# Two-layer hybrid of gated delta-rule and sliding-window attention with FFNs

A Trainium2 kernel in Tile, and a series of changes to it. Each change is traced through the code, then its result is given.

The kernel keeps 256 token rows in the constant tile `x` and runs FFN, mixer, FFN for two layers; the mixer is a gated delta rule in layer 0 and sliding-window attention in layer 1, and a final norm is stored. Weights arrive by DMA, most of them into `raw`, are split into F32R high and low parts, and `mm3` issues three TensorE matmuls per product into the PSUM tags `psA` and `psB`. ScalarE runs activations and PSUM copies, VectorE runs elementwise and recurrence arithmetic, and GpSimd builds masks, powers and products in SBUF. The generators held by `Ticker` interleave post-processing of earlier heads with later projections. Semaphores come from tracked tile dependencies, and rotating buffers of each tag order slot reuse.

## The inputs

The reference program's inputs, by name, type and shape:

~~~text
x: float32 [1, 256, 1024]
ffn1_norm: float32 [2, 1024]
ffn1_w_gu: float32 [2, 1024, 5632]
ffn1_w_down: float32 [2, 2816, 1024]
mix_norm: float32 [2, 1024]
ffn2_norm: float32 [2, 1024]
ffn2_w_gu: float32 [2, 1024, 5632]
ffn2_w_down: float32 [2, 2816, 1024]
a_w_in: float32 [1, 1024, 4112]
a_w_conv: float32 [1, 4, 3072]
a_A_log: float32 [1, 8]
a_dt_bias: float32 [1, 8]
a_out_norm: float32 [1, 128]
a_w_out: float32 [1, 1024, 1024]
b_w_in: float32 [1, 1024, 1536]
b_b_in: float32 [1, 1536]
b_sinks: float32 [1, 16]
b_w_out: float32 [1, 1024, 1024]
b_b_out: float32 [1, 1024]
final_norm: float32 [1024]
~~~

## The kernel

This version passes the check below.

~~~python
import math
from contextlib import ExitStack
import concourse.bass as bass
import concourse.tile as tile
from concourse import mybir
from concourse.masks import make_identity
from concourse._compat import with_exitstack
F32 = mybir.dt.float32
F32R = mybir.dt.float32r
AF = mybir.ActivationFunctionType
ALU = mybir.AluOpType
AX = mybir.AxisListType
P = 128
D = 1024
T = 256
NT = T // P
KT = D // P
DFF = 2816
NFF = DFF // P
EPS = 1e-6
H = 8
TAPS = 4
LEVELS = (2, 4, 8, 16)
BH = 16
BKV = 4
HD = 64
NEG = -1.0e30
TAIL = 5
class Ticker:
    def __init__(self):
        self.active = []
    def add(self, *gens):
        self.active.extend(gens)
    def tick(self):
        for gen in list(self.active):
            if next(gen, StopIteration) is StopIteration:
                self.active.remove(gen)
    def drain(self):
        while self.active:
            self.tick()
class Norm:
    def __init__(self, kern, wrow):
        self.k = kern
        self.w = kern.n4([P, D], "nw")
        kern.nc.scalar.dma_start(out=self.w, in_=wrow.partition_broadcast(P))
        self.hh = self.hl = None
    def rows(self, t):
        k, nc = self.k, self.k.nc
        ss = k.small([P, 2], "ss", 4)
        xn = k.n4([P, D], "xn")
        halves = [slice(0, 512), slice(512, 1024)]
        for n, s in enumerate(halves):
            nc.scalar.activation(xn[:, s], k.x[:, t, s], AF.Square, scale=D ** -0.5, accum_out=ss[:, n:n + 1])
        v = k.small([P, 1], "var", 4)
        nc.vector.tensor_scalar(v, ss[:, 1:2], ss[:, 0:1], EPS, op0=ALU.add, op1=ALU.add)
        r = k.small([P, 1], "rst", 4)
        nc.gpsimd.tensor_tensor(out=r, in0=v, in1=k.mhalf[:, 0:1], op=ALU.pow)
        for s in halves:
            nc.vector.scalar_tensor_tensor(
                out=xn[:, s], in0=k.x[:, t, s], scalar=r, in1=self.w[:, s], op0=ALU.mult, op1=ALU.mult)
            yield xn, s
    def tile(self, t):
        k, nc = self.k, self.k.nc
        if self.hh is None:
            self.hh = k.big([P, KT, T], "hh", F32R)
            self.hl = k.big([P, KT, T], "hl", F32R)
        for q, (xn, s) in enumerate(self.rows(t)):
            ps = k.psB("psT")
            for i in range(4):
                nc.tensor.transpose(ps[:, i * P:(i + 1) * P], xn[:, s.start + i * P:s.start + (i + 1) * P], k.ident)
            pv = ps.rearrange("p (k c) -> p k c", k=4)
            oh = self.hh[:, 4 * q:4 * q + 4, t * P:(t + 1) * P]
            nc.scalar.copy(oh, pv)
            nc.vector.tensor_sub(self.hl[:, 4 * q:4 * q + 4, t * P:(t + 1) * P], pv, oh.bitcast(F32))
    def store(self, t, out):
        for xn, s in self.rows(t):
            self.k.nc.sync.dma_start(out=out[t * P:(t + 1) * P, s], in_=xn[:, s])
class Kern:
    def __init__(self, ctx, tc):
        self.tc = tc
        self.nc = tc.nc
        self.cp = ctx.enter_context(tc.tile_pool(name="const", bufs=1))
        self.wp = ctx.enter_context(tc.tile_pool(name="wts", bufs=5))
        self.bp = ctx.enter_context(tc.tile_pool(name="big", bufs=11))
        self.sp = ctx.enter_context(tc.tile_pool(name="small", bufs=2))
        self.pp = ctx.enter_context(
            tc.tile_pool(name="ps", bufs=4, space=bass.MemoryType.PSUM)
        )
        self.consts()
    def const(self, shape, name, dt=F32):
        return self.cp.tile(shape, dt, tag=name, name=name)
    def big(self, shape, name, dt=F32):
        return self.bp.tile(shape, dt, tag="big", name=name)
    def small(self, shape, name, bufs=2, dt=F32):
        return self.sp.tile(shape, dt, tag=name, name=name, bufs=bufs)
    def s4(self, shape, name, dt=F32):
        return self.sp.tile(shape, dt, tag="s4", name=name, bufs=4)
    def n4(self, shape, name):
        return self.sp.tile(shape, F32, tag="n4", name=name, bufs=3)
    def c2(self, shape, name):
        return self.sp.tile(shape, F32, tag="c2", name=name, bufs=3)
    def c1(self, shape, name):
        return self.sp.tile(shape, F32, tag="c1", name=name, bufs=5)
    def y1(self, shape, name):
        return self.sp.tile(shape, F32, tag="y1", name=name, bufs=6)
    def psA(self, name):
        return self.pp.tile([P, 512], F32, tag="psA", name=name)
    def psB(self, name):
        return self.pp.tile([P, 512], F32, tag="psB", name=name)
    def select(self, v, pattern, base, cm, fill=0.0):
        self.nc.gpsimd.affine_select(
            out=v, in_=v, pattern=pattern, compare_op=ALU.is_ge, fill=fill,
            base=base, channel_multiplier=cm,
        )
    def consts(self):
        nc = self.nc
        self.ident = self.const([P, P], "ident")
        make_identity(nc, self.ident)
        self.ones = self.const([P, P], "ones")
        nc.gpsimd.memset(self.ones, 1.0)
        self.mhalf = self.const([P, 16], "mhalf")
        nc.gpsimd.memset(self.mhalf, -0.5)
        self.phalf = self.const([P, 8], "phalf")
        nc.gpsimd.memset(self.phalf, 0.5)
    def row_bc(self, src, n, name):
        t = self.small([P, n], name, 1)
        self.nc.scalar.dma_start(out=t, in_=src.partition_broadcast(P))
        return t
    def split(self, src, hi, lo, shape, eng=None):
        nc = self.nc
        raw = self.wp.tile(shape, F32, tag="raw", name="raw", bufs=4)
        nc.sync.dma_start(out=raw, in_=src)
        nc.scalar.copy(hi, raw)
        (eng or nc.vector).tensor_tensor(out=lo, in0=raw, in1=hi.bitcast(F32), op=ALU.subtract)
    def wpiece(self, src, a, b, eng=None, pool=None):
        if pool is None:
            hi = self.wp.tile([P, a, b], F32R, tag="whi", name="whi")
            lo = self.wp.tile([P, a, b], F32R, tag="wlo", name="wlo")
        else:
            hi, lo = pool([P, a, b], "xhi", F32R), pool([P, a, b], "xlo", F32R)
        self.split(src, hi, lo, [P, a, b], eng)
        return hi, lo
    def wcols(self, w, c0, npool=0):
        src = w[:, c0:c0 + 256].rearrange("(k p) f -> p k f", p=P)
        pieces = [self.wpiece(src[:, 4 * i:4 * i + 4, :], 4, 256,
                              eng=self.nc.gpsimd if i >= 2 - npool else None) for i in range(2)]
        return lambda k, cs: tuple(a[:, k % 4, cs] for a in pieces[k // 4])
    def wrow(self, w, k, pool=None):
        hi, lo = self.wpiece(w[k * P:(k + 1) * P, :].unsqueeze(1), 1, D, pool=pool)
        return hi[:, 0, :], lo[:, 0, :]
    def wrow2(self, w, k):
        hi = self.big([P, 2, 1, D], "whi2", F32R)
        lo = self.big([P, 2, 1, D], "wlo2", F32R)
        out = []
        for i in range(2):
            self.split(w[(k + i) * P:(k + i + 1) * P, :].unsqueeze(1), hi[:, i], lo[:, i], [P, 1, D])
            out.append((hi[:, i, 0, :], lo[:, i, 0, :]))
        return out
    def mm3(self, out, lh, ll, rh, rl, start, stop):
        nc = self.nc
        nc.tensor.matmul(out, lhsT=lh, rhs=rh, start=start, stop=False)
        nc.tensor.matmul(out, lhsT=lh, rhs=rl, start=False, stop=False)
        nc.tensor.matmul(out, lhsT=ll, rhs=rh, start=False, stop=stop)
    def proj_T(self, out, w, f, nrm):
        fs = slice(f * P, (f + 1) * P)
        for k in range(KT):
            wh, wl = w(k, fs)
            self.mm3(out, wh, wl, nrm.hh[:, k, :], nrm.hl[:, k, :], k == 0, k == KT - 1)
    def proj_N(self, out, w, t, nrm):
        ts = slice(t * P, (t + 1) * P)
        for k in range(KT):
            wh, wl = w(k, slice(0, 256))
            self.mm3(out, nrm.hh[:, k, ts], nrm.hl[:, k, ts], wh, wl, k == 0, k == KT - 1)
    def ffn(self, nrm, w_gu, w_down, after):
        nc = self.nc
        ah = [self.big([P, 8, T], "ah", F32R) for _ in range(3)]
        al = [self.big([P, 8, T], "al", F32R) for _ in range(3)]
        def glu(pg, pu):
            sg = self.c1([P, T], "sg")
            nc.scalar.activation(sg, pg[:, :T], AF.Silu)
            a = self.c1([P, T], "act")
            nc.vector.tensor_mul(a, sg, pu[:, :T])
            return a
        for c in range(DFF // 256):
            wg = self.wcols(w_gu, c * 256)
            wu = self.wcols(w_gu, DFF + c * 256)
            for f in range(2):
                pg, pu = self.psA("pg"), self.psA("pu")
                if c == 0:
                    self.proj_N(pg[:, :T], wg, f, nrm)
                    self.proj_N(pu[:, :T], wu, f, nrm)
                    a = glu(pg, pu)
                    pt = self.psB("pat")
                    for i in range(2):
                        nc.tensor.transpose(pt[:, i * P:(i + 1) * P], a[:, i * P:(i + 1) * P], self.ident)
                    pv = pt[:, :T].rearrange("p (i c) -> p i c", i=2)
                    oh = ah[0][:, 0:2, f * P:(f + 1) * P]
                    nc.scalar.copy(oh, pv)
                    nc.vector.tensor_sub(al[0][:, 0:2, f * P:(f + 1) * P], pv, oh.bitcast(F32))
                else:
                    self.proj_T(pg[:, :T], wg, f, nrm)
                    self.proj_T(pu[:, :T], wu, f, nrm)
                    a = glu(pg, pu)
                    ff = 2 * c + f
                    oh = ah[ff // 8][:, ff % 8, :]
                    nc.gpsimd.tensor_scalar(oh, a, 1.0, None, op0=ALU.mult)
                    nc.vector.tensor_sub(al[ff // 8][:, ff % 8, :], a, oh.bitcast(F32))
        acc = [[self.psB("acc") for n in range(2)] for t in range(NT)]
        dw = {}
        def part(ff, t, n):
            ts = slice(t * P, (t + 1) * P)
            ns = slice(n * 512, (n + 1) * 512)
            dh, dl = dw[ff]
            self.mm3(acc[t][n], ah[ff // 8][:, ff % 8, ts], al[ff // 8][:, ff % 8, ts],
                     dh[:, ns], dl[:, ns], ff == 0, ff == NFF - 1)
        for ff in range(NFF):
            dw[ff] = self.wrow(w_down, ff, pool=self.s4 if ff >= NFF - 2 else None)
            if ff < NFF - TAIL:
                for t in range(NT):
                    for n in range(2):
                        part(ff, t, n)
        for t in range(NT):
            for n in range(2):
                for ff in range(NFF - TAIL, NFF):
                    part(ff, t, n)
                xs = self.x[:, t, n * 512:(n + 1) * 512]
                nc.vector.scalar_tensor_tensor(
                    out=xs, in0=acc[t][n], scalar=0.5, in1=xs, op0=ALU.mult, op1=ALU.add)
            after(t)
    def out_weights(self, w_out):
        ws = [self.wrow(w_out, k) for k in range(4)]
        return ws + self.wrow2(w_out, 4) + self.wrow2(w_out, 6)
    def out_part(self, acc, oh, ol, ws, t, n, ks):
        ts = slice(t * P, (t + 1) * P)
        ns = slice(n * 512, (n + 1) * 512)
        for k in ks:
            wh, wl = ws[k]
            self.mm3(acc, oh[:, k, ts], ol[:, k, ts], wh[:, ns], wl[:, ns], k == 0, k == KT - 1)
    def out_add(self, acc, t, n):
        xs = self.x[:, t, n * 512:(n + 1) * 512]
        self.nc.vector.tensor_add(xs, xs, acc)
    def gdn_masks(self):
        nc = self.nc
        def mk(name, shape=None):
            t = self.const(shape or [P, P], name)
            nc.gpsimd.memset(t, 1.0)
            return t
        tri = mk("tri")
        self.select(tri, [[1, P]], 0, -1)
        mid = self.const([P, P], "mid")
        nc.gpsimd.tensor_scalar(mid[0:64], tri[0:64], -1.0, None, op0=ALU.add)
        nc.gpsimd.tensor_scalar(mid[64:P], tri[64:P], 0.0, None, op0=ALU.add)
        suf = mk("suf")
        self.select(suf, [[-1, P]], -1, 1)
        s32 = mk("s32")
        self.select(s32, [[1, P]], -1, -1)
        v = s32.rearrange("p (c f) -> p c f", c=4)
        self.select(v, [[-32, 4], [0, 32]], 0, 1)
        lv = {}
        for s in LEVELS:
            m = mk(f"lv{s}")
            v = m.rearrange("p (n h f) -> p n h f", h=2, f=s)
            nc.gpsimd.memset(v[:, :, 1, :], 0.0)
            n = P // (2 * s)
            self.select(v[:, :, 0, :], [[-2 * s, n], [0, s]], -s, 1)
            self.select(v[:, :, 0, :], [[2 * s, n], [0, s]], 2 * s - 1, -1)
            lv[s] = m
        ip = self.const([P, 32], "ip")
        nc.gpsimd.tensor_tensor(out=ip, in0=self.ident[:, 0:32], in1=self.ident[:, 32:64], op=ALU.add)
        for b in range(2, 4):
            nc.gpsimd.tensor_tensor(out=ip, in0=ip, in1=self.ident[:, 32 * b:32 * b + 32], op=ALU.add)
        m1 = self.const([P, 16, 2], "m1")
        nc.gpsimd.memset(m1, 0.0)
        nc.gpsimd.tensor_scalar(m1[:, :, 1], ip.rearrange("p (n h) -> p n h", h=2)[:, :, 0], 1.0, None, op0=ALU.mult)
        m1 = m1.rearrange("p n h -> p (n h)")
        self.M = dict(tri=tri, mid=mid, suf=suf, s32=s32, lv=lv, m1=m1, ip=ip)
    def gdn_prep(self, w_in, w_conv, A_log, dt_bias, out_norm):
        nc = self.nc
        wab = self.s4([P, KT, P], "wab")
        nc.gpsimd.memset(wab, 0.0)
        nc.scalar.dma_start(out=wab[:, :, 0:2 * H],
                            in_=w_in[:, 4 * D:4 * D + 2 * H].rearrange("(k p) f -> p k f", p=P))
        wh = self.s4([P, KT, P], "wabh", F32R)
        wl = self.s4([P, KT, P], "wabl", F32R)
        nc.scalar.copy(wh, wab)
        nc.vector.tensor_sub(wl, wab, wh.bitcast(F32))
        alog = self.row_bc(A_log, H, "alog")
        dtb = self.row_bc(dt_bias, H, "dtb")
        expA = self.small([P, H], "expA", 1)
        nc.scalar.activation(expA, alog, AF.Exp)
        onb = self.row_bc(out_norm, P, "onb")
        wcr = self.c1([96, P], "wcr")
        nc.scalar.dma_start(out=wcr, in_=w_conv.rearrange("j (t c) -> (j t) c", c=P))
        pw = self.psA("pw")
        nc.tensor.transpose(pw[:, 0:96], wcr, self.ident[0:96, 0:96])
        wc = self.const([P, TAPS, 24], "wc")
        nc.scalar.copy(wc, pw[:, 0:96].rearrange("p (j t) -> p j t", j=TAPS))
        return wh, wl, expA, dtb, onb, wc
    def gdn_gates(self, nrm, wh, wl, expA, dtb, Dt, wq, res):
        nc = self.nc
        M = self.M
        sh = [P, NT, H]
        def tiny(name, shape=sh):
            return self.small(shape, name, 1)
        def bc(a):
            return a.unsqueeze(1).to_broadcast(sh)
        pab = self.psB("pab")
        for k in range(KT):
            self.mm3(pab[:, :T], wh[:, k, :], wl[:, k, :], nrm.hh[:, k, :], nrm.hl[:, k, :], k == 0, k == KT - 1)
        abT = self.c1([2 * H, T], "abT")
        nc.scalar.copy(abT, pab[0:2 * H, :T])
        yield
        pt = self.psB("pabt")
        for t in range(NT):
            nc.tensor.transpose(pt[:, t * 16:t * 16 + 16], abT[:, t * P:(t + 1) * P], self.ident[0:16, 0:16])
        ab = pt[:, 0:32].rearrange("p (t c) -> p t c", t=NT)
        beta = tiny("beta")
        nc.scalar.activation(beta, ab[:, :, 0:H], AF.Exp, scale=-1.0)
        a = tiny("ga")
        nc.vector.tensor_tensor(out=a, in0=ab[:, :, H:2 * H], in1=bc(dtb), op=ALU.add)
        na = tiny("gna")
        nc.vector.scalar_tensor_tensor(out=na, in0=a, scalar=-1.0, in1=a, op0=ALU.mult, op1=ALU.min)
        e = tiny("ge")
        nc.scalar.activation(e, na, AF.Exp)
        d = tiny("gd")
        nc.vector.tensor_scalar_add(d, e, 2.0)
        nc.vector.reciprocal(d, d)
        s = tiny("gs")
        nc.vector.tensor_mul(s, e, d)
        s2 = tiny("gs2")
        nc.vector.tensor_mul(s2, s, s)
        r = tiny("gr")
        nc.vector.tensor_scalar(r, s2, 1.0 / 15, 1.0 / 13, op0=ALU.mult, op1=ALU.add)
        for q in (11, 9, 7, 5, 3, 1):
            nc.vector.tensor_mul(r, r, s2)
            nc.vector.tensor_scalar_add(r, r, 1.0 / q)
        nc.vector.tensor_mul(r, r, s)
        nc.vector.tensor_scalar_max(a, a, 0.0)
        nc.vector.scalar_tensor_tensor(out=r, in0=r, scalar=2.0, in1=a, op0=ALU.mult, op1=ALU.add)
        gg = tiny("gg")
        nc.vector.scalar_tensor_tensor(out=gg, in0=r, scalar=-1.0, in1=bc(expA), op0=ALU.mult, op1=ALU.mult)
        nc.vector.tensor_scalar_add(beta, beta, 1.0)
        nc.vector.reciprocal(beta, beta)
        yield
        pc = self.psB("pcum")
        nc.tensor.matmul(pc[:, 0:16], lhsT=M["tri"], rhs=gg, start=True, stop=True)
        nc.tensor.matmul(pc[:, 16:32], lhsT=M["suf"], rhs=gg, start=True, stop=True)
        nc.tensor.matmul(pc[:, 32:48], lhsT=M["mid"], rhs=gg, start=True, stop=True)
        nc.tensor.matmul(pc[:, 48:64], lhsT=self.ones[0:64, :], rhs=gg[0:64], start=True, stop=True)
        gc = tiny("gcol", [P, 2, NT, H])
        nc.vector.tensor_copy(gc, pc[:, 32:64].rearrange("p (e t h) -> p e t h", e=2, t=NT))
        ee = tiny("gexp", [P, 2, NT, H])
        nc.scalar.activation(ee, pc[:, 0:32].rearrange("p (e t h) -> p e t h", e=2, t=NT), AF.Exp)
        res.update(beta=beta, eG=ee[:, 0], eS=ee[:, 1])
        for t in range(NT):
            tg = self.s4([P, H, P], "tg")
            nc.gpsimd.tensor_tensor(
                out=tg, in0=M["mid"].unsqueeze(1).to_broadcast([P, H, P]),
                in1=gg[:, t, :].unsqueeze(2).to_broadcast([P, H, P]), op=ALU.mult)
            yield
            for hf in range(2):
                hs = slice(4 * hf, 4 * hf + 4)
                pr = self.psB("pR")
                nc.tensor.matmul(pr, lhsT=self.ones, rhs=tg[:, hs, :], start=True, stop=True)
                prv = pr.rearrange("p (h c) -> p h c", h=4)
                for i in range(4):
                    h = 4 * hf + i
                    nc.scalar.activation(Dt[:, t, h, :], prv[:, i, :], AF.Relu, scale=-1.0, bias=gc[:, 0, t, h:h + 1])
                    if t:
                        nc.scalar.activation(wq[:, 0, h, :], prv[:, i, :], AF.Exp, bias=gc[:, 1, t, h:h + 1])
                nc.scalar.activation(Dt[:, t, hs, :], Dt[:, t, hs, :], AF.Exp, scale=-1.0)
                self.select(Dt[:, t, hs, :], [[0, 4], [1, P]], 0, -1)
    def gdn(self, nrm, prep, w_in, w_out, after):
        nc = self.nc
        M = self.M
        wabh, wabl, expA, dtb, onb, wc = prep
        sh = [P, NT, H]
        def tiny(name):
            return self.small(sh, name, 1)
        tk = Ticker()
        Dt = self.big([P, NT, H, P], "Dt")
        zs = self.big([P, NT, H, P], "zs")
        kT = self.big([P, H, T], "kT")
        wq = self.big([P, 2, H, P], "wq")
        kk2 = self.big([P, 2, H, P], "kk2")
        kd, keg, qd, wT = kk2[:, 0], kk2[:, 1], wq[:, 0], wq[:, 1]
        ssk, sv, br, nbr, ssq, rq, rq2 = (tiny(n) for n in ("ssk", "ks", "kbr", "knbr", "ssq", "rq", "rq2"))
        res = {}
        late = {}
        yfs = {}
        def bc(a, t, hs):
            return a[:, t, hs].unsqueeze(2).to_broadcast([P, hs.stop - hs.start, P])
        def Y_(t, h):
            return yfs[h // 4][:, t * 4 + h % 4, :]
        def transp(src, name):
            ps = self.psB(name)
            for i in range(2):
                for t in range(NT):
                    o = (t * 2 + i) * P
                    nc.tensor.transpose(ps[:, o:o + P], src(i)[:, t * P:(t + 1) * P], self.ident)
            return ps.rearrange("p (t h c) -> p t h c", h=2, t=NT)
        def sumsq(pv, ss, h0):
            for i in range(2):
                for t in range(NT):
                    j = self.small([P, P], "junk", 1)
                    nc.scalar.activation(j, pv[:, t, i, :], AF.Square, accum_out=ss[:, t, h0 + i:h0 + i + 1])
        def kpost(c):
            hs = slice(2 * c, 2 * c + 2)
            pv = transp(lambda i: kT[:, 2 * c + i, :], "pkn")
            nc.scalar.copy(kd[:, hs, :], pv[:, 0])
            nc.scalar.copy(keg[:, hs, :], pv[:, 1])
            sumsq(pv, ssk, 2 * c)
            yield
        def chain(g):
            gs = slice(4 * g, 4 * g + 4)
            yield from kpost(2 * g + 1)
            beta, eG, eS = res["beta"], res["eG"], res["eS"]
            a = ssk[:, :, gs]
            nc.vector.tensor_scalar_add(a, a, EPS)
            nc.vector.reciprocal(br[:, :, gs], a)
            nc.vector.tensor_mul(br[:, :, gs], br[:, :, gs], beta[:, :, gs])
            nc.vector.tensor_scalar_mul(nbr[:, :, gs], br[:, :, gs], -1.0)
            nc.gpsimd.tensor_tensor(out=sv[:, :, gs], in0=a, in1=self.phalf.rearrange("p (t h) -> p t h", t=NT), op=ALU.pow)
            nb = self.big([P, 2, 8, P], "nb")
            nf, n32 = nb[:, 0], nb[:, 1]
            for t in range(NT):
                us = slice(4 * t, 4 * t + 4)
                pk = self.psB("pkk")
                for i in range(4):
                    kt = kT[:, 4 * g + i, t * P:(t + 1) * P]
                    nc.tensor.matmul(pk[:, i * P:(i + 1) * P], lhsT=kt, rhs=kt, start=True, stop=True)
                for i in range(4):
                    h = 4 * g + i
                    nc.scalar.activation(nf[:, 4 * t + i, :], pk[:, i * P:(i + 1) * P], AF.Copy, scale=nbr[:, t, h:h + 1])
                nc.vector.tensor_mul(nf[:, us, :], nf[:, us, :], Dt[:, t, gs, :])
                nc.gpsimd.tensor_tensor(out=n32[:, us, :], in0=nf[:, us, :],
                                        in1=M["s32"].unsqueeze(1).to_broadcast([P, 4, P]), op=ALU.mult)
            Y = self.y1([P, 8, 32], "Y")
            X = self.y1([P, 8, 32], "X")
            for b in range(4):
                bs = slice(32 * b, 32 * b + 32)
                nc.vector.tensor_tensor(out=Y[bs], in0=nf[bs, :, bs],
                                        in1=M["m1"][bs].unsqueeze(1).to_broadcast([32, 8, 32]), op=ALU.mult)
            nc.vector.tensor_tensor(out=Y, in0=Y, in1=M["ip"].unsqueeze(1).to_broadcast([P, 8, 32]), op=ALU.add)
            nc.vector.transpose(X.rearrange("p h c -> p (h c)"), Y.rearrange("p h c -> p (h c)"))
            nc.gpsimd.tensor_tensor(out=kd[:, gs, :], in0=kd[:, gs, :], in1=bc(eS, 0, gs), op=ALU.mult)
            nc.gpsimd.tensor_tensor(out=keg[:, gs, :], in0=keg[:, gs, :], in1=bc(eG, 1, gs), op=ALU.mult)
            yield
            for s in LEVELS:
                tf = self.s4([P, 8, 4, 32], "tf")
                for q in range(2):
                    pd = wide("pt1", lambda i: n32[:, i, :], X, q)
                    nc.vector.tensor_tensor(
                        out=tf[:, 4 * q:4 * q + 4], in0=pd.unsqueeze(2).to_broadcast([P, 4, 4, 32]),
                        in1=M["lv"][s].rearrange("p (b c) -> p b c", b=4).unsqueeze(1).to_broadcast([P, 4, 4, 32]),
                        op=ALU.mult)
                yield
                Y2 = self.y1([P, 8, 32], "Y")
                for q in range(2):
                    pd = wide("py", lambda i: tf[:, i].rearrange("p b c -> p (b c)"), Y, q)
                    nc.vector.tensor_add(Y2[:, 4 * q:4 * q + 4], Y[:, 4 * q:4 * q + 4], pd)
                Y = Y2
                X = self.y1([P, 8, 32], "X")
                nc.vector.transpose(X.rearrange("p h c -> p (h c)"), Y.rearrange("p h c -> p (h c)"))
                yield
            yf = self.s4([P, 8, P], "yf")
            nc.gpsimd.memset(yf, 0.0)
            pt = self.psB("pt1")
            t32 = self.y1([P, 8, 32], "t32")
            for i in range(8):
                for b in (0, 2):
                    e, o = slice(32 * b, 32 * b + 32), slice(32 * b + 32, 32 * b + 64)
                    nc.tensor.matmul(pt[o, i * 32:i * 32 + 32], lhsT=nf[e, i, o], rhs=X[e, i, :], start=True, stop=True)
            for b in (1, 3):
                bs = slice(32 * b, 32 * b + 32)
                nc.scalar.copy(t32[bs], pt[bs, 0:256].rearrange("p (h c) -> p h c", h=8))
            for b in range(4):
                bs = slice(32 * b, 32 * b + 32)
                nc.vector.tensor_copy(yf[bs, :, bs], Y[bs])
            yield
            py = self.psB("py")
            for i in range(8):
                for b in (0, 2):
                    e, o = slice(32 * b, 32 * b + 32), slice(32 * b + 32, 32 * b + 64)
                    nc.tensor.matmul(py[e, i * 32:i * 32 + 32], lhsT=t32[o, i, :], rhs=Y[o, i, :], start=True, stop=True)
            for b in (0, 2):
                e = slice(32 * b, 32 * b + 32)
                nc.scalar.copy(yf[e, :, 32 * b + 32:32 * b + 64], py[e, 0:256].rearrange("p (h c) -> p h c", h=8))
            yield
            lo_, hi_ = slice(0, 64), slice(64, 128)
            px = self.psB("px")
            for i in range(8):
                nc.tensor.transpose(px[lo_, i * 64:i * 64 + 64], yf[lo_, i, lo_], self.ident[lo_, lo_])
            xa = self.c2([P, 8, 64], "xa")
            nc.scalar.copy(xa[lo_], px[lo_].rearrange("p (h c) -> p h c", h=8))
            yield
            pt = self.psB("pt1")
            for i in range(8):
                nc.tensor.matmul(pt[hi_, i * 64:i * 64 + 64], lhsT=nf[lo_, i, hi_], rhs=xa[lo_, i, :],
                                 start=True, stop=True)
            nc.scalar.copy(xa[hi_], pt[hi_].rearrange("p (h c) -> p h c", h=8))
            yield
            py = self.psB("py")
            for i in range(8):
                nc.tensor.matmul(py[lo_, i * 64:i * 64 + 64], lhsT=xa[hi_, i, :], rhs=yf[hi_, i, hi_],
                                 start=True, stop=True)
            nc.vector.tensor_copy(yf[lo_, :, hi_], py[lo_].rearrange("p (h c) -> p h c", h=8))
            yfs[g] = yf
        def wide(name, lhsT, rhs, q):
            ps = self.psB(name)
            for i in range(4):
                nc.tensor.matmul(ps[:, i * P:(i + 1) * P], lhsT=lhsT(4 * q + i),
                                 rhs=rhs[:, 4 * q:4 * q + 4, :].rearrange("p h c -> p (h c)"), start=True, stop=True)
            return ps.rearrange("p (n c) -> p n c", c=32)[:, 0:16:5, :]
        def qpost(c):
            qT = late["qT"]
            pq = self.psB("pkq")
            hs = slice(2 * c, 2 * c + 2)
            for t in range(NT):
                for i in range(2):
                    h = 2 * c + i
                    ts = slice(t * P, (t + 1) * P)
                    o = (2 * t + i) * P
                    nc.tensor.matmul(pq[:, o:o + P], lhsT=kT[:, h, ts], rhs=qT[:, h, ts], start=True, stop=True)
            nc.vector.tensor_mul(Dt[:, :, hs, :], Dt[:, :, hs, :], pq.rearrange("p (t h c) -> p t h c", t=NT, h=2))
            nc.gpsimd.tensor_tensor(out=qd[:, hs, :], in0=qd[:, hs, :], in1=qT[:, hs, P:T], op=ALU.mult)
            sumsq(transp(lambda i: qT[:, 2 * c + i, :], "pqn"), ssq, 2 * c)
            yield
        def vpost(c, vT):
            u = late["u"]
            pv = transp(lambda i: vT[:, i, :], "pvn")
            hs = slice(2 * c, 2 * c + 2)
            for t in range(NT):
                nc.vector.tensor_tensor(out=u[:, t, hs, :], in0=pv[:, t], in1=bc(sv, t, hs), op=ALU.mult)
            yield
        def conv(col0, dst, npool, start):
            w = self.wcols(w_in, col0, npool)
            for f in range(2):
                ct = col0 // P + f
                ps = self.psA("pcv")
                self.proj_T(ps[:, :T], w, f, nrm)
                c = self.c1([P, T], "cv")
                nc.scalar.activation(c, ps[:, :T], AF.Copy, scale=wc[:, 3, ct:ct + 1])
                for j in (2, 1, 0):
                    s = 3 - j
                    nc.vector.scalar_tensor_tensor(
                        out=c[:, s:], in0=ps[:, 0:T - s], scalar=wc[:, j, ct:ct + 1],
                        in1=c[:, s:], op0=ALU.mult, op1=ALU.add)
                nc.scalar.activation(dst(f), c, AF.Silu)
                tk.tick()
            tk.add(*start)
        def zproj(c, t, w):
            pz = self.psA("pz")
            self.proj_N(pz[:, :T], w, t, nrm)
            z = zs[:, t, 2 * c:2 * c + 2, :]
            nc.scalar.activation(z, pz[:, :T].rearrange("p (h c) -> p h c", h=2), AF.Silu)
            nc.gpsimd.tensor_tensor(out=z, in0=z, in1=onb.unsqueeze(1).to_broadcast([P, 2, P]), op=ALU.mult)
        w = [self.wcols(w_in, 3 * D + c * 256) for c in range(2)]
        zproj(0, 0, w[0])
        zproj(1, 0, w[1])
        tk.add(self.gdn_gates(nrm, wabh, wabl, expA, dtb, Dt, wq, res))
        tk.tick()
        for c in range(2):
            zproj(c, 1, w[c])
            tk.tick()
        for c in range(4):
            conv(D + c * 256, lambda f: kT[:, 2 * c + f, :], 1, [chain(c // 2) if c % 2 else kpost(c)])
        w = self.wcols(w_in, 3 * D + 2 * 256)
        for t in range(NT):
            zproj(2, t, w)
            tk.tick()
        late["qT"] = self.big([P, H, T], "qT")
        for c in range(4):
            conv(c * 256, lambda f: late["qT"][:, 2 * c + f, :], 1, [qpost(c)])
        late["u"] = u = self.big([P, NT, H, P], "u")
        for c in range(4):
            vT = self.c2([P, 2, T], "vT")
            conv(2 * D + c * 256, lambda f: vT[:, f, :], 1, [vpost(c, vT)])
        tk.tick()
        nc.vector.tensor_scalar_add(ssq, ssq, EPS)
        nc.gpsimd.tensor_tensor(out=rq, in0=ssq, in1=self.mhalf[:, 0:16].rearrange("p (t h) -> p t h", t=NT), op=ALU.pow)
        nc.vector.tensor_mul(rq2, rq, rq)
        tk.drain()
        G = [slice(4 * g, 4 * g + 4) for g in range(2)]
        def four(name, mms, pool=None):
            ps = (pool or self.psB)(name)
            for i in range(4):
                mms(ps[:, i * P:(i + 1) * P], i)
            return ps.rearrange("p (h c) -> p h c", h=4)
        def mm(out, lhsT, rhs, start=True, stop=True):
            nc.tensor.matmul(out, lhsT=lhsT, rhs=rhs, start=start, stop=stop)
        S = self.s4([P, H, P], "S")
        oT_h = self.big([P, KT, T], "oTh", F32R)
        oT_l = self.big([P, KT, T], "oTl", F32R)
        po = {}
        def u_of(t, g):
            pu = four("puu", lambda o, i: mm(o, Y_(t, 4 * g + i), u[:, t, 4 * g + i, :]))
            nc.vector.tensor_tensor(out=u[:, t, G[g], :], in0=pu, in1=bc(br, t, G[g]), op=ALU.mult)
        def fin(t, g, so):
            v = self.small([P, 4], "vo")
            nc.vector.tensor_mul(v, so, rq2[:, t, G[g]])
            nc.vector.tensor_scalar(v, v, 1.0 / (P * P), EPS, op0=ALU.mult, op1=ALU.add)
            f = self.small([P, 4], "fo")
            nc.gpsimd.tensor_tensor(out=f, in0=v, in1=self.mhalf[:, 0:4], op=ALU.pow)
            nc.vector.scalar_tensor_tensor(out=f, in0=f, scalar=P ** -0.5, in1=rq[:, t, G[g]],
                                           op0=ALU.mult, op1=ALU.mult)
            return f
        def squares(pv):
            so = self.small([P, 4], "so")
            for i in range(4):
                j = self.small([P, P], "junk", 1)
                nc.scalar.activation(j, pv[:, i, :], AF.Square, accum_out=so[:, i:i + 1])
            return so
        def post(t, g):
            f = fin(t, g, squares(po[t, g]))
            on = self.c2([P, 4, P], "on")
            for i in range(4):
                nc.vector.scalar_tensor_tensor(out=on[:, i, :], in0=po[t, g][:, i, :], scalar=f[:, i:i + 1],
                                               in1=zs[:, t, 4 * g + i, :], op0=ALU.mult, op1=ALU.mult)
            pT = self.psA("poT")
            for i in range(4):
                nc.tensor.transpose(pT[:, i * P:(i + 1) * P], on[:, i, :], self.ident)
            pv = pT.rearrange("p (h c) -> p h c", h=4)
            oh = oT_h[:, G[g], t * P:(t + 1) * P]
            nc.scalar.copy(oh, pv)
            nc.vector.tensor_sub(oT_l[:, G[g], t * P:(t + 1) * P], pv, oh.bitcast(F32))
        for g in range(2):
            u_of(0, g)
        for g in range(2):
            pw = four("pwt", lambda o, i: mm(o, keg[:, 4 * g + i, :], Y_(1, 4 * g + i)))
            nc.scalar.copy(wT[:, G[g], :], pw)
        w = self.wcols(w_in, 3 * D + 3 * 256)
        for g in range(2):
            pS = four("pS", lambda o, i: mm(o, kd[:, 4 * g + i, :], u[:, 0, 4 * g + i, :]))
            nc.vector.tensor_copy(S[:, G[g], :], pS)
        for g in range(2):
            u_of(1, g)
        for g in range(2):
            po[0, g] = four("po", lambda o, i: mm(o, Dt[:, 0, 4 * g + i, :], u[:, 0, 4 * g + i, :]))
        for g in range(2):
            pw = four("pws", lambda o, i: mm(o, wT[:, 4 * g + i, :], S[:, 4 * g + i, :]), self.psA)
            for i in range(4):
                h = 4 * g + i
                nc.vector.scalar_tensor_tensor(out=u[:, 1, h, :], in0=pw[:, i, :], scalar=nbr[:, 1, h:h + 1],
                                               in1=u[:, 1, h, :], op0=ALU.mult, op1=ALU.add)
        zproj(3, 0, w)
        post(0, 0)
        zproj(3, 1, w)
        post(0, 1)
        def o1(o, i, g):
            h = 4 * g + i
            mm(o, qd[:, h, :], S[:, h, :], True, False)
            mm(o, Dt[:, 1, h, :], u[:, 1, h, :], False, True)
        ws = self.out_weights(w_out)
        acc = [self.psA("acc") for n in range(2)]
        for g in range(2):
            po[1, g] = four("po", lambda o, i: o1(o, i, g))
        self.out_part(acc[0], oT_h, oT_l, ws, 0, 0, range(KT))
        self.out_add(acc[0], 0, 0)
        post(1, 0)
        self.out_part(acc[1], oT_h, oT_l, ws, 0, 1, range(KT))
        self.out_add(acc[1], 0, 1)
        post(1, 1)
        after(0)
        for n in range(2):
            a = self.psA("acc")
            self.out_part(a, oT_h, oT_l, ws, 1, n, range(KT))
            self.out_add(a, 1, n)
        after(1)
    def swa_masks(self):
        nc = self.nc
        m = self.const([P, 2, P], "swam")
        nc.gpsimd.memset(m, 0.0)
        self.select(m[:, 0, :], [[1, P]], -1, -1, NEG)
        self.select(m[:, 1, :], [[-1, P]], 0, 1, NEG)
        self.swam = m
    def swa_prep(self, b_in, sinks, b_out):
        nc = self.nc
        bq = self.c1([10, P], "bq")
        nc.scalar.dma_start(out=bq, in_=b_in[0:10 * P].rearrange("(n c) -> n c", c=P))
        bv = self.c1([P, 2 * P], "bv")
        nc.scalar.dma_start(out=bv, in_=b_in[10 * P:12 * P].partition_broadcast(P))
        sk = self.row_bc(sinks, BH, "sk")
        bo = self.s4([P, D], "bo")
        nc.scalar.dma_start(out=bo, in_=b_out.partition_broadcast(P))
        pb = self.psA("pb")
        nc.tensor.transpose(pb[:, 0:10], bq, self.ident[0:10, 0:10])
        bcol = self.const([P, 10], "bcol")
        nc.scalar.copy(bcol, pb[:, 0:10])
        return bcol, bv, sk, bo
    def swa(self, nrm, prep, w_in, w_out, after):
        nc = self.nc
        bcol, bv, sk, bo = prep
        mask = self.swam
        NP = BH // 2
        kz = self.big([P, BKV, 2, T], "kz")
        nc.gpsimd.memset(kz, 0.0)
        qT = self.big([P, NP, T], "qT")
        v = self.c2([P, NT, BKV * HD], "v")
        tk = Ticker()
        wv = self.wcols(w_in, D + 256)
        w0 = self.wcols(w_in, 0)
        for t in range(NT):
            ts = slice(t * P, (t + 1) * P)
            ps = self.psA("pv")
            self.proj_N(ps[:, :T], wv, t, nrm)
            nc.vector.tensor_add(v[:, t, :], ps[:, :T], bv)
            ps = self.psA("pq")
            self.proj_N(ps[:, :T], w0, t, nrm)
            qn = self.c1([P, T], "qn")
            nc.scalar.copy(qn, ps[:, :T])
            pt = self.psB("pqt")
            for j in range(2):
                nc.tensor.transpose(pt[:, j * P:(j + 1) * P], qn[:, j * P:(j + 1) * P], self.ident)
                nc.scalar.activation(qT[:, j, ts], pt[:, j * P:(j + 1) * P], AF.Identity, bias=bcol[:, j:j + 1])
            nc.gpsimd.tensor_tensor(out=self.x[:, t, :], in0=self.x[:, t, :], in1=bo, op=ALU.add)
        w = self.wcols(w_in, D)
        for f in range(2):
            ps = self.psA("pk")
            self.proj_T(ps[:, :T], w, f, nrm)
            for i in range(2):
                src = slice(64 * i, 64 * i + 64)
                for half in range(2):
                    dst = slice(64 * half, 64 * half + 64)
                    if half == i:
                        nc.scalar.activation(kz[dst, 2 * f + i, half, :], ps[src, :T], AF.Identity,
                                             bias=bcol[src, 8 + f:9 + f])
                    else:
                        nc.vector.tensor_scalar(kz[dst, 2 * f + i, half, :], ps[src, :T],
                                                bcol[src, 8 + f:9 + f], None, op0=ALU.add)
        oT_h = self.big([P, KT, T], "oTh", F32R)
        oT_l = self.big([P, KT, T], "oTl", F32R)
        def attend(j):
            kv = j // 2
            at = self.big([P, 2048], "att")
            sc, pT = {}, {}
            for b in range(NT):
                n = (b + 1) * P
                o = 256 * b
                sc[b] = at[:, o:o + 2 * n].rearrange("p (h k) -> p h k", h=2)
                pT[b] = at[:, 1024 + o:1024 + o + 2 * n].rearrange("p (i k q) -> p i k q", i=2, k=b + 1)
            m = self.small([P, 2, NT], "smx", 4)
            for b in range(NT):
                n = (b + 1) * P
                ps = self.psB("psc")
                pv = ps[:, 0:2 * n].rearrange("p (h k) -> p h k", h=2)
                nc.tensor.matmul(pv, lhsT=qT[:, j, b * P:(b + 1) * P], rhs=kz[:, kv, :, 0:n], start=True, stop=True)
                mk = mask.rearrange("p b k -> p (b k)") if b else mask[:, 1, :]
                nc.vector.scalar_tensor_tensor(
                    out=sc[b], in0=pv, scalar=HD ** -0.5, in1=mk.unsqueeze(1).to_broadcast([P, 2, n]),
                    op0=ALU.mult, op1=ALU.add)
                nc.vector.tensor_reduce(out=m[:, :, b], in_=sc[b], axis=AX.X, op=ALU.max)
            skb = sk[:, 2 * j:2 * j + 2].unsqueeze(2).to_broadcast([P, 2, NT])
            nc.vector.tensor_tensor(out=m, in0=m, in1=skb, op=ALU.max)
            es = self.small([P, 2, NT], "ses", 4)
            nc.vector.tensor_tensor(out=es, in0=skb, in1=m, op=ALU.subtract)
            nc.vector.tensor_scalar_mul(m, m, -1.0)
            nc.scalar.activation(es, es, AF.Exp)
            l = self.small([P, 2, NT], "sl", 4)
            for b in range(NT):
                for i in range(2):
                    nc.scalar.activation(sc[b][:, i, :], sc[b][:, i, :], AF.Exp, bias=m[:, i, b:b + 1],
                                         accum_out=l[:, i, b:b + 1])
            nc.vector.tensor_add(l, l, es)
            nc.vector.reciprocal(l, l)
            for b in range(NT):
                for i in range(2):
                    nc.gpsimd.tensor_scalar(sc[b][:, i, :], sc[b][:, i, :], l[:, i, b:b + 1], None, op0=ALU.mult)
            yield
            yield
            for b in range(NT):
                ps = self.psB("ppt")
                for i in range(2):
                    for kt in range(b + 1):
                        o = (i * (b + 1) + kt) * P
                        nc.tensor.transpose(ps[:, o:o + P], sc[b][:, i, kt * P:(kt + 1) * P], self.ident)
                n = 2 * (b + 1) * P
                (nc.scalar.copy if b else nc.vector.tensor_copy)(
                    pT[b], ps[:, 0:n].rearrange("p (i k q) -> p i k q", i=2, k=b + 1))
            yield
            po = self.psA("po")
            for b in range(NT):
                for i in range(2):
                    for kt in range(b + 1):
                        nc.tensor.matmul(po[64 * i:64 * i + 64, b * P:(b + 1) * P],
                                         lhsT=v[:, kt, kv * HD:(kv + 1) * HD], rhs=pT[b][:, i, kt, :],
                                         start=kt == 0, stop=kt == b)
            oh = oT_h[:, j, :]
            nc.scalar.copy(oh, po[:, :T])
            nc.vector.tensor_sub(oT_l[:, j, :], po[:, :T], oh.bitcast(F32))
        tk.add(attend(0))
        for c in range(1, 4):
            w = self.wcols(w_in, c * 256)
            for f in range(2):
                j = 2 * c + f
                ps = self.psA("pq")
                self.proj_T(ps[:, :T], w, f, nrm)
                nc.scalar.activation(qT[:, j, :], ps[:, :T], AF.Identity, bias=bcol[:, j:j + 1])
                tk.tick()
                tk.add(attend(j - 1))
        ws = self.out_weights(w_out)
        tk.tick()
        tk.add(attend(NP - 1))
        acc = [self.psA("acc") for n in range(2)]
        for ks in (range(0, 3), range(3, 5), range(5, 6), range(6, 7)):
            self.out_part(acc[0], oT_h, oT_l, ws, 0, 0, ks)
            tk.tick()
            self.out_part(acc[1], oT_h, oT_l, ws, 0, 1, ks)
        tk.drain()
        for n in range(2):
            self.out_part(acc[n], oT_h, oT_l, ws, 0, n, range(7, 8))
            self.out_add(acc[n], 0, n)
        after(0)
        for n in range(2):
            a = self.psA("acc")
            self.out_part(a, oT_h, oT_l, ws, 1, n, range(KT))
            self.out_add(a, 1, n)
        after(1)
@with_exitstack
def tile_hybrid_gdn_swa(
    ctx: ExitStack, tc: tile.TileContext,
    x, ffn1_norm, ffn1_w_gu, ffn1_w_down, mix_norm, ffn2_norm, ffn2_w_gu, ffn2_w_down,
    a_w_in, a_w_conv, a_A_log, a_dt_bias, a_out_norm, a_w_out,
    b_w_in, b_b_in, b_sinks, b_w_out, b_b_out, final_norm, out,
):
    K = Kern(ctx, tc)
    K.x = K.const([P, NT, D], "x")
    for t in range(NT):
        tc.nc.sync.dma_start(out=K.x[:, t, :], in_=x[0, t * P:(t + 1) * P, :])
    nrm = Norm(K, ffn1_norm[0])
    for t in range(NT):
        nrm.tile(t)
    K.gdn_masks()
    K.swa_masks()
    for layer in range(2):
        nxt = Norm(K, mix_norm[layer])
        K.ffn(nrm, ffn1_w_gu[layer], ffn1_w_down[layer], nxt.tile)
        nrm = nxt
        if layer == 0:
            prep = K.gdn_prep(a_w_in[0], a_w_conv[0], a_A_log[0], a_dt_bias[0], a_out_norm[0])
            nxt = Norm(K, ffn2_norm[layer])
            K.gdn(nrm, prep, a_w_in[0], a_w_out[0], nxt.tile)
        else:
            prep = K.swa_prep(b_b_in[0], b_sinks[0], b_b_out[0])
            nxt = Norm(K, ffn2_norm[layer])
            K.swa(nrm, prep, b_w_in[0], b_w_out[0], nxt.tile)
        nrm = nxt
        if layer == 0:
            nxt = Norm(K, ffn1_norm[1])
            K.ffn(nrm, ffn2_w_gu[layer], ffn2_w_down[layer], nxt.tile)
            nrm = nxt
        else:
            nxt = Norm(K, final_norm)
            K.ffn(nrm, ffn2_w_gu[layer], ffn2_w_down[layer], lambda t: nxt.store(t, out[0]))
_INS = ['x', 'ffn1_norm', 'ffn1_w_gu', 'ffn1_w_down', 'mix_norm', 'ffn2_norm', 'ffn2_w_gu', 'ffn2_w_down',
        'a_w_in', 'a_w_conv', 'a_A_log', 'a_dt_bias', 'a_out_norm', 'a_w_out',
        'b_w_in', 'b_b_in', 'b_sinks', 'b_w_out', 'b_b_out', 'final_norm']
_OUTS = [((1, 256, 1024), 'float32')]
def kernel(**inputs):
    import numpy as _np
    import concourse.bacc as _bacc
    import concourse.tile as _tile
    from concourse import mybir as _mybir
    from concourse.bass_utils import run_bass_kernel_spmd as _run
    nc = _bacc.Bacc("TRN2", target_bir_lowering=False, num_devices=1)
    arrays, args = {}, []
    for name in _INS:
        a = _np.ascontiguousarray(inputs[name])
        arrays[f"in_{name}_dram"] = a
        args.append(nc.dram_tensor(f"in_{name}_dram", a.shape, _mybir.dt.from_np(a.dtype), kind="ExternalInput").ap())
    for i, (shape, dtype) in enumerate(_OUTS):
        dt = _mybir.dt.from_np(_np.dtype(dtype))
        args.append(nc.dram_tensor(f"out_{i}_dram", shape, dt, kind="ExternalOutput").ap())
    with _tile.TileContext(nc, schedule_with_timeline_sim=True) as tc:
        tile_hybrid_gdn_swa(tc, *args)
    r = _run(nc, [arrays], core_ids=[0])
    return r.results[0]["out_0_dram"]
~~~

## The check

Each version is built for the chip and then run in the instruction-level simulator with its race detector on. The run must end, and the outputs must be finite and agree with the reference within bounds. A version can fail by a data race (a PSUM bank conflict among them), a semaphore race, a deadlock, NaN or inf, wrong values, a read of memory that it has not written, or a refusal by the build. The simulator fills memory that was never written with NaN and refuses most reads of bytes that still belong to an earlier tile. Tile gives a tile its slot at its first write; tiles of one tag take their slots in the order in which the code first writes them, while other ready work may be reordered; a deadlock over slots is found when the kernel is built.

## Change 1, to the kernel above

~~~diff
--- before.py
+++ after.py
@@ -348,7 +348,9 @@
         nc.tensor.matmul(pc[:, 32:48], lhsT=M["mid"], rhs=gg, start=True, stop=True)
         nc.tensor.matmul(pc[:, 48:64], lhsT=self.ones[0:64, :], rhs=gg[0:64], start=True, stop=True)
         gc = tiny("gcol", [P, 2, NT, H])
-        nc.vector.tensor_copy(gc, pc[:, 32:64].rearrange("p (e t h) -> p e t h", e=2, t=NT))
+        pcv = pc[:, 32:64].rearrange("p (e t h) -> p e t h", e=2, t=NT)
+        nc.vector.tensor_scalar_mul(gc[:, 0], pcv[:, 0], -1.0)
+        nc.vector.tensor_copy(gc[:, 1], pcv[:, 1])
         ee = tiny("gexp", [P, 2, NT, H])
         nc.scalar.activation(ee, pc[:, 0:32].rearrange("p (e t h) -> p e t h", e=2, t=NT), AF.Exp)
         res.update(beta=beta, eG=ee[:, 0], eS=ee[:, 1])
@@ -365,10 +367,9 @@
                 prv = pr.rearrange("p (h c) -> p h c", h=4)
                 for i in range(4):
                     h = 4 * hf + i
-                    nc.scalar.activation(Dt[:, t, h, :], prv[:, i, :], AF.Relu, scale=-1.0, bias=gc[:, 0, t, h:h + 1])
+                    nc.scalar.activation(Dt[:, t, h, :], prv[:, i, :], AF.Exp, bias=gc[:, 0, t, h:h + 1])
                     if t:
                         nc.scalar.activation(wq[:, 0, h, :], prv[:, i, :], AF.Exp, bias=gc[:, 1, t, h:h + 1])
-                nc.scalar.activation(Dt[:, t, hs, :], Dt[:, t, hs, :], AF.Exp, scale=-1.0)
                 self.select(Dt[:, t, hs, :], [[0, 4], [1, P]], 0, -1)
     def gdn(self, nrm, prep, w_in, w_out, after):
         nc = self.nc
~~~

The change stores `gc[:, 0]` negated and computes `Dt` with one `Exp` activation per head, in place of a `Relu` followed by a negated `Exp`. Two things are to be checked: whether every reader of `gc` receives the sign and half it expects, and whether entries of `Dt` outside the kept triangle, whose exponent has no upper clamp, leave `self.select` as exact zeros.

Write G for the running sum of `gg` down a tile. `pcv[:, 0]` is G[p] − G[63], `pcv[:, 1]` is G[63], and `prv` holds G[c] − G[63]. With half 0 negated, the bias `gc[:, 0, t, h:h + 1]` makes the `Dt` exponent G[c] − G[p]. `wq` takes half 1 and still gets G[c]. Both readers receive the right sign and half.

`gg` is minus softplus times `expA`, so G falls along the tile. For c >= p the exponent is at most 0. For c < p it is the positive sum of −`gg` over p − c tokens, up to 127 of them, and `AF.Exp` evaluates those columns before `self.select` runs. An fp32 exp overflows above 88.7. Softplus of 0 is 0.69, so a head with `expA` of 3 steps 2.08 per token and overflows after 43 tokens.

For such a head the activation reading `pR` emits inf below the diagonal. `select` then puts `fill=0.0` over those entries, but the check fails on the non-finite activation output.

Verdict: it produces NaN or inf.

Result: the version produced NaN or inf.

~~~text
NonfiniteError: dt.float32@pR_2436_set:[[512, 128], [1, 128]]_acted has 4857 nonfinite elements, 29.644775390625%
~~~

## Change 2, to the kernel above

~~~diff
--- before.py
+++ after.py
@@ -348,7 +348,9 @@
         nc.tensor.matmul(pc[:, 32:48], lhsT=M["mid"], rhs=gg, start=True, stop=True)
         nc.tensor.matmul(pc[:, 48:64], lhsT=self.ones[0:64, :], rhs=gg[0:64], start=True, stop=True)
         gc = tiny("gcol", [P, 2, NT, H])
-        nc.vector.tensor_copy(gc, pc[:, 32:64].rearrange("p (e t h) -> p e t h", e=2, t=NT))
+        pcv = pc[:, 32:64].rearrange("p (e t h) -> p e t h", e=2, t=NT)
+        nc.vector.tensor_scalar_mul(gc[:, 0], pcv[:, 0], -1.0)
+        nc.vector.tensor_copy(gc[:, 1], pcv[:, 1])
         ee = tiny("gexp", [P, 2, NT, H])
         nc.scalar.activation(ee, pc[:, 0:32].rearrange("p (e t h) -> p e t h", e=2, t=NT), AF.Exp)
         res.update(beta=beta, eG=ee[:, 0], eS=ee[:, 1])
~~~

The change fills `gc` with two VectorE instructions, storing `gc[:, 0]` as the negated first half of `pcv` and `gc[:, 1]` as a plain copy of the second. Two things are to be checked: whether the `Relu` activation that writes `Dt` combines `scale=-1.0` with a bias of the sign its decay needs, and whether the `Exp` activation into `wq` still finds its expected value in `gc[:, 1]`.

With G the running sum of `gg`, the `mid` matmul makes `pcv[:, 0]` equal G[p] − G[63], and `prv` holds G[c] − G[63]. The Trainium skill's ScalarE page states that an activation computes func(scale·in + bias). The untouched `AF.Relu` line has `scale=-1.0`, so the decay max(0, G[p] − G[c]) needs a bias of +(G[p] − G[63]). `gc[:, 0]` now holds the opposite sign, and the line yields max(0, 2G[63] − G[c] − G[p]).

The following `AF.Exp` with `scale=-1.0` gives exp(min(0, G[c] + G[p] − 2G[63])). `gg` is never positive, so for p <= c <= 63 the sum is at least 0 and `Dt` is 1, with no decay at all. At p = c = 127 it is exp(2(G[127] − G[63])), where the diagonal needs 1.

`gc[:, 1]` is a plain copy of G[63], so the `wq` activation still forms exp(G[c]). Every element is written and finite, but `Dt` weights both `nf` and the `po` matmuls, so wrong decays reach `x` and the output values are wrong.

Verdict: it gives wrong values.

Result: the version gave wrong values.

~~~text
output 0 (1, 256, 1024): relative error 8.509e-01 (under 2e-2 is asked for); farthest at (0, 88, 668): 30.292739868164062 for -7.564190864562988
~~~

## Change 3, to the kernel above

~~~diff
--- before.py
+++ after.py
@@ -576,10 +576,13 @@
         for c in range(4):
             vT = self.c2([P, 2, T], "vT")
             conv(2 * D + c * 256, lambda f: vT[:, f, :], 1, [vpost(c, vT)])
+        w = self.wcols(w_in, 3 * D + 2 * 256)
+        zproj(2, 0, w)
         tk.tick()
         nc.vector.tensor_scalar_add(ssq, ssq, EPS)
         nc.gpsimd.tensor_tensor(out=rq, in0=ssq, in1=self.mhalf[:, 0:16].rearrange("p (t h) -> p t h", t=NT), op=ALU.pow)
         nc.vector.tensor_mul(rq2, rq, rq)
+        zproj(2, 1, w)
         tk.drain()
         G = [slice(4 * g, 4 * g + 4) for g in range(2)]
         def four(name, mms, pool=None):
~~~

The change loads the third `z` weight block again after the value convolutions and calls `zproj(2, 0, w)` and `zproj(2, 1, w)` around the `tk.tick()` that precedes `tk.drain()`. Two things are to be checked: whether `zs` holds `Silu` times `onb` applied once for those heads when `post` reads it, and whether the added `whi`, `wlo`, `raw` and `psA` tiles can all obtain slots in code order.

`zproj` starts from a fresh `pz`: `proj_N` opens it with `k == 0` as start, `AF.Silu` writes `zs[:, t, 4:6, :]` from that PSUM tile, and GpSimd then multiplies the slice by `onb` in place. The earlier product is overwritten by the Silu and never feeds the second multiply. Tracked dependencies order the old multiply, new Silu, new multiply, and the reads in `post`. `nrm.hh`, `nrm.hl` and `onb` are still live, since `zproj(3, 0, w)` reads them later. `post` finds Silu times `onb`, applied once.

The added `wcols` takes two of five `whi`, two of five `wlo` and two of four `raw`. The last `conv` holds two `whi` and two `wlo`, so four of five of each are held before its matmuls end; the slots of earlier blocks, and the two that the next `wcols` needs, are freed by matmuls earlier in the code. Each `chain` ends at its 15th tick, during the value convolutions, so the tick between the calls advances only the last `vpost`, which takes `psB` and asks for no `whi`, `wlo` or `psA`. Each `pz` takes one of four `psA` buffers and is released after its Silu, so every slot request is met in code order.

Verdict: it passes the check.

Result: the version passed the check.
